# A change to a kernel

A Trainium2 kernel in raw Bass. Each change is traced through the code before it is run; then its result is given, and at the end why.

## The inputs

From the reference program:

~~~python
D_MODEL = 1024
BATCH = 1
SEQ = 512
DEPTH = 1
CHUNK = 64
Q_BLOCK = 128
FOX_HEADS = D_MODEL // 128
FOX_HD = 64
FOX_W = FOX_HEADS * FOX_HD
ML_HEADS = 4
ML_HD = D_MODEL // 8
ML_W = ML_HEADS * ML_HD
CONV_K = 4
N_MEM = 256
X_HEADS = 4
X_HD = D_MODEL // X_HEADS
D_FF = 4 * D_MODEL
N_BRANCH = 2
EPS = 1e-6
SPLIT_SIZES = (FOX_W, FOX_W, FOX_W, FOX_HEADS,
               2 * ML_W, ML_W, ML_W, ML_HEADS, ML_HEADS,
               N_BRANCH * D_MODEL)
IN_WIDTH = sum(SPLIT_SIZES)
SPLIT_POINTS = tuple(int(s) for s in np.cumsum(SPLIT_SIZES)[:-1])
kernel_name = "hybrid_fox_mlstm_gated_trunk"
_drawn_inputs = setup_inputs
def setup_inputs(seed: int = 0) -> dict:
    key = jax.random.key(seed)
    ks = jax.random.split(key, 32)
    f32 = jnp.float32
    def nrm(k, shape, fan_in):
        return jax.random.normal(k, shape, f32) * (fan_in ** -0.5)
    def gain(k, shape):
        return 1.0 + 0.02 * jax.random.normal(k, shape, f32)
    return {
        "x": jax.random.normal(ks[0], (BATCH, SEQ, D_MODEL), f32),
        "mem": jax.random.normal(ks[1], (BATCH, N_MEM, D_MODEL), f32),
        "norm_mix": gain(ks[2], (DEPTH, D_MODEL)),
        "norm_xattn": gain(ks[3], (DEPTH, D_MODEL)),
        "norm_mem": gain(ks[4], (DEPTH, D_MODEL)),
        "norm_mlp": gain(ks[5], (DEPTH, D_MODEL)),
        "w_in": nrm(ks[6], (DEPTH, D_MODEL, IN_WIDTH), D_MODEL),
        "b_fox_f": jax.random.uniform(ks[7], (DEPTH, FOX_HEADS), f32, 2.0, 5.0),
        "b_mlstm_i": 0.1 * jax.random.normal(ks[8], (DEPTH, ML_HEADS), f32),
        "b_mlstm_f": jax.random.uniform(ks[9], (DEPTH, ML_HEADS), f32, 3.0, 6.0),
        "b_gate": 0.01 * jax.random.normal(ks[10], (DEPTH, N_BRANCH * D_MODEL), f32),
        "conv_w": nrm(ks[11], (DEPTH, CONV_K, 2 * ML_W), CONV_K),
        "conv_b": 0.01 * jax.random.normal(ks[12], (DEPTH, 2 * ML_W), f32),
        "mlstm_norm": gain(ks[13], (DEPTH, ML_W)),
        "w_up_fox": nrm(ks[14], (DEPTH, FOX_W, D_MODEL), FOX_W),
        "w_up_mlstm": nrm(ks[15], (DEPTH, ML_W, D_MODEL), ML_W),
        "w_mix_out": nrm(ks[16], (DEPTH, D_MODEL, D_MODEL), D_MODEL),
        "w_xq": nrm(ks[17], (DEPTH, D_MODEL, D_MODEL), D_MODEL),
        "w_xkv": nrm(ks[18], (DEPTH, D_MODEL, 2 * D_MODEL), D_MODEL),
        "w_xo": nrm(ks[19], (DEPTH, D_MODEL, D_MODEL), D_MODEL),
        "w_mlp_in": nrm(ks[20], (DEPTH, D_MODEL, D_FF), D_MODEL),
        "w_mlp_out": nrm(ks[21], (DEPTH, D_FF, D_MODEL), D_FF),
        "norm_final": gain(ks[22], (D_MODEL,)),
    }
def setup_inputs(seed=0):
    import zlib
    import numpy as np
    out = dict(_drawn_inputs(seed))
    spreads = {}
    factors = {'norm_mix': 4.647,
     'norm_xattn': 8.0,
     'norm_mem': 8.0,
     'norm_mlp': 9.179,
     'b_mlstm_i': 64.0,
     'b_gate': 8.0,
     'conv_b': 24.327,
     'mlstm_norm': 8.0,
     'norm_final': 22.46}
    for name, (base, spread) in spreads.items():
        noise = np.random.default_rng([zlib.crc32(name.encode()), seed]).standard_normal(out[name].shape)
        drawn = base * np.exp(spread * noise) if base else spread * noise
        out[name] = __import__('jax').numpy.asarray(drawn.astype(out[name].dtype))
    for name, factor in factors.items():
        out[name] = (out[name] * factor).astype(out[name].dtype)
    return out
~~~

## The kernel

This version passes the check below. Parts that the changes do not touch are left out, as marked.

~~~python
from contextlib import ExitStack
import concourse.bass as bass
from concourse import mybir
F32 = mybir.dt.float32
F32R = mybir.dt.float32r
BF16 = mybir.dt.bfloat16
I32 = mybir.dt.int32
ALU = mybir.AluOpType
ACT = mybir.ActivationFunctionType
AX_X = mybir.AxisListType.X
P = 128
TOK = 512
NT = TOK // P
DM = 1024
KT = DM // P
FF = 4 * DM
MEM = 256
FOX_HEADS, FOX_HD = 8, 64
ML_HEADS, ML_HD = 4, 128
X_HEADS, X_HD = 4, 256
HALF_W = 512
CONV_K = 4
EPS = 1e-6
HIDE = -1e30
C_FQ, C_FK, C_FV, C_FF = 0, 512, 1024, 1536
C_MQ, C_MK, C_MV, C_MO, C_MI, C_GF, C_GM = 1544, 2056, 2568, 3080, 3592, 3600, 4624
RING = 12
LOT = 4
STAGES = 2
HEAD_AHEAD = 3
N_FOX = FOX_HEADS * NT
N_ML = ML_HEADS * NT
N_X = X_HEADS * NT
ML0, X0 = N_FOX, N_FOX + N_ML
KB = 1024
def make_units():
    u = [
        ("fox_v", "w_in", 0, KT, C_FV, NT),
        ("fox_q", "w_in", 0, KT, C_FQ, 4),
        ("fox_k", "w_in", 0, KT, C_FK, 4),
        ("conv_q", "w_in", 0, KT, C_MQ, 4),
        ("conv_k", "w_in", 0, KT, C_MK, 4),
        ("ml_v", "w_in", 0, KT, C_MV, NT),
        ("ml_o", "w_in", 0, KT, C_MO, 4),
        ("gate_fox0", "w_in", 0, KT, C_GF, 4),
        ("gate_ml0", "w_in", 0, KT, C_GM, 4),
        ("gate_fox1", "w_in", 0, KT, C_GF + HALF_W, 4),
        ("up_fox0", "w_up_fox", 0, 4, 0, 4),
        ("up_ml0", "w_up_mlstm", 0, 4, 0, 4),
        ("gate_ml1", "w_in", 0, KT, C_GM + HALF_W, 4),
        ("up_fox1", "w_up_fox", 0, 4, HALF_W, 4),
        ("up_ml1", "w_up_mlstm", 0, 4, HALF_W, 4),
        ("mix0", "w_mix_out", 0, KT, 0, NT),
# ... lines 54 to 71 left out
UNITS = make_units()
UNIT = {u[0]: n for n, u in enumerate(UNITS)}
SLAB0 = [sum(u[3] for u in UNITS[:n]) for n in range(len(UNITS) + 1)]
GROUP0 = [sum(u[5] for u in UNITS[:n]) for n in range(len(UNITS) + 1)]
def make_halves():
    halves = []
    for n, u in enumerate(UNITS):
        cs, groups = range(u[3] // 4), range(u[5])
        if u[0] == "mlp_in0":
            halves += [(n, j, c, 0, TOK - P) for j in (0, 1) for c in cs]
            halves += [(n, j, c, TOK - P, TOK) for j in (0, 1) for c in cs]
            groups = groups[2:]
        width = MEM if u[0].startswith("mem_k") else TOK
        halves += [(n, j, c, 0, width) for j in groups for c in cs]
    return halves
HALVES = make_halves()
HALF_AT = {h[:3]: i for i, h in enumerate(HALVES)}
FIRST_HALF = {h[0]: i for i, h in reversed(list(enumerate(HALVES)))}
def group_end(n, j):
    return HALF_AT[(n, j, UNITS[n][3] // 4 - 1)] + 1
def kind(n):
    return UNITS[n][0].rstrip("0123456789")
def order(n):
    return int(UNITS[n][0][len(kind(n)):] or 0)
def by_tokens(n):
    return kind(n) in ("fox_v", "ml_v", "mix", "mem_v", "x_out", "mlp_out")
def free_after(pair):
    s = 2 * pair + 1 - RING
    if s < 0:
        return -1
    n = max(i for i in range(len(UNITS)) if SLAB0[i] <= s)
    return HALF_AT[(n, UNITS[n][5] - 1, (s - SLAB0[n]) // 4)]
def make_steps():
    steps = []
    at = {}
    def before(h, *what):
        at.setdefault(h, ([], []))[0].extend(what)
    def after(h, *what):
        at.setdefault(h, ([], []))[1].extend(what)
    def first(name):
        return FIRST_HALF[UNIT[name]]
    steps += [("norm", 0), ("split_weights", 0), ("norm_turn", 0), ("norm_split", 0), ("split_weights", 1),
              ("norm", 1), ("split_weights", 2), ("split_weights", 3)]
    after(1, ("norm_turn", 1), ("norm_split", 1), ("norm", 2))
    after(2, ("norm_turn", 2), ("norm_split", 2), ("norm", 3))
    after(4, ("norm_turn", 3), ("norm_split", 3), ("split_weights", 4), ("split_weights", 5))
    before(first("fox_q") + 2, ("parameters", 0))
    before(first("fox_q") + 6, ("gates", 0))
    after(first("fox_q") + 6, ("gate_rows", 0))
    before(first("fox_k"), ("gate_turn", 0))
    before(first("conv_q") - 4, ("decay", 0))
    h0 = first("conv_q")
    place = [h0 + t + (2 if t >= ML0 else 0) for t in range(X0)]
    for t in range(X0):
        before(place[t] + 4, ("values", t))
    for t in range(X0):
        before(place[t] + 2, ("turn", t))
    for t in range(X0):
        if t == 0:
            before(place[t], ("head_split", 0))
        before(place[t], ("scores", t))
        after(place[t], ("probs", t))
    for t in range(X0):
        after(place[t] + 2, ("turned", t))
    for h in range(1, FOX_HEADS):
        after(place[NT * h] - HEAD_AHEAD, ("head_split", h))
    for c in range(KT):
        g = group_end(UNIT["conv_q" if c < 4 else "conv_k"], c % 4) - 1
        after(g + 1, ("conv_tanh", c))
        after(g + 2, ("conv_silu", c))
    for t in range(2 * NT - 1, ML0, 2 * NT):
        after(place[t] + 4, ("fox_split", t // (2 * NT)))
    for h in range(ML_HEADS):
        w = place[ML0 + NT * h + NT - 1] + 4
        after(w, ("ml_quotient", h))
        after(w + 1, ("ml_squares", h))
        after(w + 2, ("ml_norm", h))
        before(w + 4, ("ml_turn", h))
        after(w + 4, ("ml_split", h))
    before(first("up_ml0"), ("load_residual", 0))
    for m in range(4):
        after(first("up_fox1") + m, ("merge_split", m))
    for m in range(4, KT):
        after(first("up_ml1") + m - 4, ("merge_split", m))
    h = first("mix0")
    for i in range(MEM // P):
        after(h + 2 * i + 2, ("norm", NT + i))
        after(h + 2 * i + 4, ("norm_turn", NT + i), ("norm_split", NT + i))
    for unit, n0, last in (("mix1", NT + 2, 5), ("x_out1", 2 * NT + 2, 3)):
        n = UNIT[unit]
        for i in range(NT):
            g = group_end(n, i) - 1
            after(g, ("norm", n0 + i))
            after(g + (2 if i < NT - 1 else last), ("norm_turn", n0 + i), ("norm_split", n0 + i))
    n = UNIT[f"mlp_out{2 * FF // DM - 1}"]
    for i in range(NT):
        after(group_end(n, i) - 1, ("norm", 3 * NT + 2 + i), ("store", i))
    hx = first("x_q1")
    for t in range(N_X):
        w = hx + t if t < N_X // 2 else hx + N_X // 2 + 5 * (t - N_X // 2) // 8
        before(w + 1, ("turn", X0 + t))
        after(w + 1, ("turned", X0 + t))
        before(w, ("scores", X0 + t))
        after(w, ("probs", X0 + t))
    for h, w in enumerate((first("mem_v1"), first("mem_v1") + 1, first("x_out0"), first("x_out0"))):
        before(w, ("x_values", h))
        after(w, ("x_split", h))
    pairs = {}
    for pair in range(RING // 2, SLAB0[-1] // 2):
        f = free_after(pair)
        n = max(i for i in range(len(UNITS)) if SLAB0[i] <= 2 * pair)
        need = FIRST_HALF[n] + (2 * pair - SLAB0[n]) // 4
        pairs.setdefault(max(f, min(f + 1 + pair % 2, need - 2)), []).append(pair)
    for i, (n, j, c, *_) in enumerate(HALVES):
        b, a = at.pop(i, ([], []))
        steps += b + [("half", i)]
        steps += [("split_weights", p) for p in pairs.get(i, []) if p % 4 >= 2]
        soon = [x for x in a if x[0] in ("probs", "turned", "conv_tanh", "conv_silu", "split_weights")]
        steps += soon
        if c == UNITS[n][3] // 4 - 1 and HALF_AT[(n, j, c)] == i:
            steps.append(("take", GROUP0[n] + j))
        steps += [x for x in a if x not in soon]
        steps += [("split_weights", p) for p in pairs.get(i, []) if p % 4 < 2]
    assert not at, at
    return steps
def trunk(nc, x, mem, norm_mix, norm_xattn, norm_mem, norm_mlp, w_in, b_fox_f, b_mlstm_i, b_mlstm_f,
# ... lines 198 to 202 left out
    with ExitStack() as ctx:
        def sem(name):
            return ctx.enter_context(nc.semaphore(name))
        def sb(name, shape, dt=F32):
            return ctx.enter_context(nc.sbuf_tensor(name, shape, dt))
# ... lines 208 to 239 left out
        def at(name, kb, shape, dt=F32):
            return nc.alloc_sbuf_tensor_at(name, shape, dt, offset=a0 + int(kb * KB))
        A1 = 96
        act1_hi, act1_lo = at("act1_hi", A1, [P, KT, TOK], F32R), at("act1_lo", A1 + 16, [P, KT, TOK], F32R)
        fox_q, fox_k, fox_v = (at(n, 8 * i, [P, 4, TOK]) for i, n in enumerate(("fox_q", "fox_k", "fox_v")))
        ml_q, ml_k, ml_v = (at(n, 24 + 8 * i, [P, 4, TOK]) for i, n in enumerate(("ml_q", "ml_k", "ml_v")))
        yf_hi, yf_lo = at("yf_hi", 0, [P, 4, TOK], F32R), at("yf_lo", 8, [P, 4, TOK], F32R)
# ... lines 247 to 257 left out
        gate_f = at("gate_f", 70.5, [P, KT, TOK])
        q_pair, k_pair = at("q_pair", 70.5, [P, 2, TOK], F32R), at("k_pair", 74.5, [P, 2, TOK], F32R)
        k_low = at("k_low", 78.5, [P, 2, TOK], F32R)
        ml_th = at("ml_th", 86.5, [P, 4, TOK])
        w16 = at("w16", 94.5, [P, KT, 16])
        w16_hi, w16_lo = at("w16_hi", 95, [P, KT, 16], F32R), at("w16_lo", 95.5, [P, KT, 16], F32R)
        upto = at("upto", 84, [P, P])
        beyond = at("beyond", 84.5, [P, P])
        minus1 = at("minus1", 85, [P, P])
        ones = at("ones", 85.5, [P, P])
        x_tok = at("x_tok", 24, [P, NT, DM])
        scaled = at("scaled", 72, [P, 2, DM])
        row_a = at("row_a", 80, [P, DM])
        row_b = at("row_b", 92, [P, DM])
        act2_hi, act2_lo = at("act2_hi", 0, [P, KT, TOK], F32R), at("act2_lo", 16, [P, KT, TOK], F32R)
        mem_k = at("mem_k", 32, [P, KT, MEM])
        h_tok = at("h_tok", 40, [P, NT, DM])
        mem_hi, mem_lo = at("mem_hi", 56, [P, KT, MEM], F32R), at("mem_lo", 64, [P, KT, MEM], F32R)
        mem_v = at("mem_v", 84, [P, MEM // P, DM])
        mem_tok = at("mem_tok", 86.5, [P, MEM // P, DM])
        x_prob = at("x_prob", 72, [P, 2, MEM])
        x_q = at("x_q", A1, [P, KT, TOK])
        x_prob_t = at("x_prob_t", A1 + 16, [P, X_HEADS, MEM // P, TOK])
        relu = at("relu", 56, [P, 2, TOK])
        relu2 = at("relu2", 60, [P, 2, TOK])
        result = at("result", 72, [P, 2, DM])
        bank = [ctx.enter_context(nc.psum_tensor(f"bank{i}", [P, 512], F32)) for i in range(8)]
        s_x = sem("s_x")
        s_xt = [sem(f"s_x{i}") for i in range(NT)]
        s_small = sem("s_small")
        s_const = sem("s_const")
        s_mem = sem("s_mem")
        s_residual = sem("s_residual")
        s_row_x, s_row_a, s_row_b = sem("s_row_x"), sem("s_row_a"), sem("s_row_b")
        s_param, s_pturned = sem("s_param"), sem("s_pturned")
        s_lot = [sem(f"s_lot{i}") for i in range(STAGES)]
        s_high = sem("s_high")
        s_low = sem("s_low")
        s_half = sem("s_half")
        s_taken = [sem("s_taken0"), sem("s_taken1")]
        s_squares, s_scaled, s_nturn = sem("s_squares"), sem("s_scaled"), sem("s_nturn")
        s_nhigh, s_nlow = sem("s_nhigh"), sem("s_nlow")
        s_w16h, s_w16 = sem("s_w16h"), sem("s_w16")
        s_grows, s_gturn = sem("s_grows"), sem("s_gturn")
        s_gate = sem("s_gate")
        s_gabs, s_gexp, s_gln, s_forget = sem("s_gabs"), sem("s_gexp"), sem("s_gln"), sem("s_forget")
        s_rows, s_dhigh, s_dlow, s_sums = sem("s_rows"), sem("s_dhigh"), sem("s_dlow"), sem("s_sums")
        s_score, s_peak, s_exp, s_prob = sem("s_score"), sem("s_peak"), sem("s_exp"), sem("s_prob")
        s_headh, s_headl = sem("s_headh"), sem("s_headl")
        s_pturn, s_pt, s_value = sem("s_pturn"), sem("s_pt"), sem("s_value")
        s_yfh, s_yfl = sem("s_yfh"), sem("s_yfl")
        s_emt, s_hm = sem("s_emt"), sem("s_hm")
        s_numer = sem("s_numer")
        s_mturn, s_mgate, s_ymh, s_yml = sem("s_mturn"), sem("s_mgate"), sem("s_ymh"), sem("s_yml")
        s_conv_u = sem("s_conv_u")
        s_acc, s_tanh, s_silu = sem("s_acc"), sem("s_tanh"), sem("s_silu")
        s_merged, s_merh, s_merl = sem("s_merged"), sem("s_merh"), sem("s_merl")
        s_xv, s_oh, s_ol = sem("s_xv"), sem("s_oh"), sem("s_ol")
        s_relu, s_relu2, s_ah, s_al = sem("s_relu"), sem("s_relu2"), sem("s_ah"), sem("s_al")
        s_result = sem("s_result")
        s_out = [sem("s_out0"), sem("s_out1")]
        s_chain = sem("s_chain")
        s_prep = sem("s_prep")
        block = ctx.enter_context(nc.Block())
        def taken(eng, g):
            eng.wait_ge(s_taken[g % 2], g // 2 + 1)
        def group_done(eng, g):
            n = max(i for i in range(len(UNITS)) if GROUP0[i] <= g)
            eng.wait_ge(s_half, group_end(n, g - GROUP0[n]))
        def unit_done(eng, name):
            n = UNIT[name]
            eng.wait_ge(s_half, group_end(n, UNITS[n][5] - 1))
        def task(t):
            h, i = (t // NT, t % NT) if t < ML0 else ((t - ML0) // NT, t % NT)
            return h, i, P * (i + 1)
        def head_rows(h):
            lower, upper = slice(0, FOX_HD), slice(FOX_HD, P)
            return (lower, upper) if h % 2 == 0 else (upper, lower)
        def x_bank(h, d):
            return bank[(6 if h < X_HEADS - 1 else 2) + d]
        def decay_at(i):
            return P * i * (i + 1) // 2
        n_norm = 3 * NT + 2
        def norm_source(n):
            if n < NT:
                return x_tok[:, n, :]
            if n < NT + 2:
                return mem_tok[:, n - NT, :]
            return h_tok[:, (n - NT - 2) % NT, :]
        def norm_gains(n):
            return ((row_a, s_row_x, 1), (row_a, s_row_a, 1), (row_b, s_row_b, 1), (row_a, s_row_a, 2),
                    (row_b, s_row_b, 2))[0 if n < NT else 1 if n < NT + 2 else 2 + (n - NT - 2) // NT]
        def norm_target(n, b):
            ks = slice(4 * b, 4 * b + 4)
            if n < NT:
                return act1_hi[:, ks, P * n:P * n + P], act1_lo[:, ks, P * n:P * n + P]
            if n < NT + 2:
                i = n - NT
                return mem_hi[:, ks, P * i:P * i + P], mem_lo[:, ks, P * i:P * i + P]
            i = (n - NT - 2) % NT
            if n < 2 * NT + 2:
                return act2_hi[:, ks, P * i:P * i + P], act2_lo[:, ks, P * i:P * i + P]
            return act1_hi[:, ks, P * i:P * i + P], act1_lo[:, ks, P * i:P * i + P]
        @block.sync
        def _(sp):
            def load_x(i):
                sp.dma_start(x_tok[:, i, :], x[P * i:P * i + P, :]).then_inc(s_xt[i], 16)
# ... lines 365 to 393 left out
            def fill(ins):
                nonlocal n
                ins.then_inc(s_const, 1)
                n += 1
# ... lines 398 to 424 left out
            def small(dst, src):
                nonlocal n_small
                with nc.allow_non_contiguous_dma(reason="small parameters"):
                    pool.dma_start(dst, src, allow_slow_non_contiguous=True).then_inc(s_small, 16)
                n_small += 1
# ... lines 430 to 442 left out
            def load_row(row, gains, s):
                pool.dma_start(row[:], gains.partition_broadcast(P)).then_inc(s, 16)
# ... lines 445 to 451 left out
        def _(act):
            def copy(dst, src, **k):
                return act.activation(dst, src, ACT.Copy, **k)
            def high_weights(pair):
                lot = pair // 2
                act.wait_ge(s_lot[lot % STAGES], 16 * (lot // STAGES + 1))
                f = free_after(pair)
                if f >= 0:
                    act.wait_ge(s_half, f + 1)
                r = (2 * pair) % RING
                copy(w_hi[:, r:r + 2, :], stage[:, lot % STAGES, 2 * (pair % 2):2 * (pair % 2) + 2, :])\
                    .then_inc(s_high, 1)
            def take(g):
                n = max(i for i in range(len(UNITS)) if GROUP0[i] <= g)
                j, k, b = g - GROUP0[n], kind(n), bank[g % 2]
                free = s_taken[g % 2]
                if k in ("fox_q", "up_fox", "up_ml", "mix", "x_out", "mlp_out"):
                    return
                group_done(act, g)
                if k == "fox_k":
                    copy(fox_k[:, j, :], b[:]).then_inc(free, 1)
                elif k == "fox_v":
                    copy(fox_v[:, j, :], b[:]).then_inc(free, 1)
                elif k == "ml_v":
                    copy(ml_v[:, j, :], b[:]).then_inc(free, 1)
                elif k in ("conv_q", "conv_k"):
                    c = j + (4 if k == "conv_k" else 0)
                    if c == 0:
                        act.wait_ge(s_const, N_CONST)
                    if c >= 2:
                        act.wait_ge(s_acc, c - 1)
                    copy(conv_u[:, c % 2, 3:3 + TOK], b[:]).then_inc(s_conv_u, 1)
                    if c >= 2:
                        act.wait_ge(s_silu, c - 1)
# ... lines 486 to 500 left out
                elif k == "mem_k":
                    copy(mem_k[:, 4 * order(n) + j, :], b[:, 0:MEM]).then_inc(free, 1)
                elif k == "x_q":
                    act.activation(x_q[:, 4 * order(n) + j, :], b[:], ACT.Copy, scale=X_HD ** -0.5).then_inc(free, 1)
                elif k == "mem_v":
                    copy(mem_v[:, j, HALF_W * order(n):HALF_W * (order(n) + 1)], b[:]).then_inc(free, 1)
                elif k == "mlp_in":
                    a = 4 * order(n) + j
# ... lines 509 to 511 left out
                    act.wait_ge(s_relu2, a + 1)
                    copy(act2_hi[:, a % KT, :], relu2[:, a % 2, :]).then_inc(s_ah, 1)
            def norm(n):
                if n < NT:
                    act.wait_ge(s_xt[n], 16)
                elif n < NT + 2:
                    act.wait_ge(s_mem, 16)
                else:
                    i = (n - NT - 2) % NT
                    u = ("mix1", "x_out1", f"mlp_out{2 * FF // DM - 1}")[(n - NT - 2) // NT]
                    taken(act, GROUP0[UNIT[u]] + i)
                if 2 <= n < n_norm + 2:
                    act.wait_ge(s_scaled, n - 1 if n < n_norm else n_norm)
# ... lines 525 to 532 left out
            for step, n in steps:
                if step == "split_weights":
                    high_weights(n)
                elif step == "take":
                    take(n)
                elif step == "norm":
                    norm(n)
                elif step == "norm_split":
                    for b in range(2):
                        act.wait_ge(s_nturn, 2 * n + b + 1)
                        copy(norm_target(n, b)[0],
                             bank[2 + 2 * (n % 2) + b][:].rearrange("p (k t) -> p k t", k=4)).then_inc(s_nhigh, 1)
                elif step == "conv_tanh":
                    act.wait_ge(s_acc, n + 1)
                    act.activation(conv_th[:, n % 2, :], conv_acc[:, n % 2, :], ACT.Tanh).then_inc(s_tanh, 1)
                elif step == "gate_rows":
                    act.wait_ge(s_gate, 1)
                    copy(gate_rows[:], bank[6][0:16, :]).then_inc(s_grows, 1)
                elif step == "gate_turn":
                    act.wait_ge(s_gabs, 1)
                    act.activation(soft16[:, 1], soft16[:, 0], ACT.Exp, scale=-1.0).then_inc(s_gexp, 1)
                    act.wait_ge(s_gexp, 1)
                    act.activation(soft16[:, 2], soft16[:, 1], ACT.Ln, bias=1.0).then_inc(s_gln, 1)
                elif step == "decay":
                    for i in range(NT):
                        act.wait_ge(s_rows, i + 1)
                        copy(decay[0:rows, decay_at(i):decay_at(i + 1)], bank[2 + i][0:rows, 0:P * (i + 1)])\
                            .then_inc(s_dhigh, 1)
                elif step == "head_split":
                    if n == 0:
                        for u in ("fox_q", "fox_k"):
                            taken(act, GROUP0[UNIT[u] + 1] - 1)
                            taken(act, GROUP0[UNIT[u] + 1] - 2)
                    if n >= 2:
                        act.wait_ge(s_score, NT * (n - 1))
                    own, other = head_rows(n)
                    copy(q_pair[own, n % 2, :], fox_q[own, n // 2, :]).then_inc(s_headh, 1)
                    copy(k_pair[own, n % 2, :], fox_k[own, n // 2, :]).then_inc(s_headh, 1)
                    copy(k_pair[other, n % 2, :], fox_k[own, n // 2, :]).then_inc(s_headh, 1)
                elif step == "probs" and n < ML0:
                    _, _, keys = task(n)
                    act.wait_ge(s_peak, n + 1)
                    if n >= 2:
                        act.wait_ge(s_pturn, n - 1)
                    act.activation(prob[:, n % 2, 0:keys], bank[2 + n % 2][:, 0:keys], ACT.Exp,
                                   bias=peak[:, n % 2:n % 2 + 1], accum_out=total[:, n % 2:n % 2 + 1])\
                        .then_inc(s_exp, 1)
                elif step == "probs" and n < X0:
                    _, _, keys = task(n)
                    act.wait_ge(s_peak, n + 1)
                    act.wait_ge(s_prob, n)
                    act.activation(dwt[:, 0:keys], bank[2 + n % 2][:, 0:keys], ACT.Exp,
                                   bias=ml_m[:, n % 2, 1:2]).then_inc(s_exp, 1)
                elif step == "probs":
                    act.wait_ge(s_peak, n + 1)
                    if n - X0 >= 2:
                        act.wait_ge(s_pturn, n - 1)
                    act.activation(x_prob[:, n % 2, :], bank[2 + n % 2][:, 0:MEM], ACT.Exp,
                                   bias=peak[:, n % 2:n % 2 + 1], accum_out=total[:, n % 2:n % 2 + 1])\
                        .then_inc(s_exp, 1)
                elif step == "turned" and n < X0:
                    _, _, keys = task(n)
# ... lines 595 to 597 left out
                    src = bank[4 + n % 2] if n < ML0 else bank[4]
                    copy(prob_t[:, n % 2, 0:keys], src[:, 0:keys]).then_inc(s_pt, 1)
                elif step == "turned":
                    h, i = (n - X0) // NT, n % NT
                    act.wait_ge(s_pturn, n + 1)
                    copy(x_prob_t[:, h, :, P * i:P * i + P],
                         bank[4 + n % 2][:, 0:MEM].rearrange("p (k t) -> p k t", k=2)).then_inc(s_pt, 1)
                elif step == "fox_split":
                    act.wait_ge(s_value, 2 * NT * (n + 1))
                    copy(yf_hi[:, n, :], bank[6 + n % 2][:]).then_inc(s_yfh, 1)
                elif step == "ml_quotient":
                    act.wait_ge(s_prob, ML0 + NT * (n + 1))
# ... lines 610 to 620 left out
                elif step == "x_split":
                    for d in range(2):
                        act.wait_ge(s_xv, 2 * n + d + 1)
                        copy(act2_hi[:, 2 * n + d, :], x_bank(n, d)[:]).then_inc(s_oh, 1)
        @block.vector
        def _(dve):
            links = [0]
            def link(ins):
                links[0] += 1
                ins.then_inc(s_chain, 1)
                dve.wait_ge(s_chain, links[0])
            def inverse_root(dst, val, half, tmp):
                link(dve.tensor_scalar(tmp.bitcast(I32), val.bitcast(I32), 1, None, ALU.arith_shift_right))
                link(dve.tensor_scalar(dst.bitcast(I32), tmp.bitcast(I32), -1.0, float(0x5F3759DF), ALU.mult, ALU.add))
                for _ in range(3):
                    if dst.shape[1] == 1:
                        link(dve.scalar_tensor_tensor(tmp, dst, half, dst, ALU.mult, ALU.mult))
                    else:
                        link(dve.tensor_tensor(tmp, dst, dst, ALU.mult))
                        link(dve.tensor_tensor(tmp, tmp, half, ALU.mult))
                    link(dve.scalar_tensor_tensor(dst, tmp, 1.5, dst, ALU.add, ALU.mult))
            def mean_square(val, half, squares, width):
                link(dve.tensor_scalar(val, squares, 1.0 / width, EPS, ALU.mult, ALU.add))
                link(dve.tensor_scalar(half, squares, -0.5 / width, -0.5 * EPS, ALU.mult, ALU.add))
            def low_weights(pair):
                dve.wait_ge(s_high, pair + 1)
                lot, r = pair // 2, (2 * pair) % RING
                src = stage[:, lot % STAGES, 2 * (pair % 2):2 * (pair % 2) + 2, :]
                dve.tensor_tensor(w_lo[:, r:r + 2, :], src, w_hi[:, r:r + 2, :].bitcast(F32), ALU.subtract)\
                   .then_inc(s_low, 1)
            def take(g):
                n = max(i for i in range(len(UNITS)) if GROUP0[i] <= g)
                j, k, b = g - GROUP0[n], kind(n), bank[g % 2]
                free = s_taken[g % 2]
                if k == "fox_q":
                    group_done(dve, g)
                    dve.tensor_scalar(fox_q[:, j, :], b[:], FOX_HD ** -0.5, None, ALU.mult).then_inc(free, 1)
                elif k in ("conv_q", "conv_k"):
                    c = j + (4 if k == "conv_k" else 0)
                    u, acc = conv_u[:, c % 2, :], conv_acc[:, c % 2, :]
                    taken(dve, g)
                    for q in range(CONV_K - 1):
                        ins = dve.scalar_tensor_tensor(acc, u[:, q:q + TOK], conv_taps[:, c, q:q + 1], acc,
# ... lines 664 to 667 left out
                elif k == "up_fox":
                    group_done(dve, g)
                    t = 4 * order(n) + j
                    taken(dve, GROUP0[UNIT[f"gate_fox{order(n)}"]] + j)
                    dve.scalar_tensor_tensor(gate_f[:, t, :], gate_f[:, t, :], 1.0, b[:], ALU.add, ALU.mult)\
                       .then_inc(free, 1)
                elif k == "up_ml":
                    group_done(dve, g)
                    t = 4 * order(n) + j
                    taken(dve, GROUP0[UNIT[f"gate_ml{order(n)}"]] + j)
                    dve.scalar_tensor_tensor(gate_m[:, j, :], gate_m[:, j, :], 1.0, b[:], ALU.add, ALU.mult)\
                       .then_inc(free, 1)
                    taken(dve, g)
                    taken(dve, GROUP0[UNIT[f"up_fox{order(n)}"]] + j)
                    dve.tensor_tensor(gate_f[:, t, :], gate_f[:, t, :], gate_m[:, j, :], ALU.add)\
                       .then_inc(s_merged, 1)
                elif k in ("mix", "x_out", "mlp_out"):
# ... lines 685 to 688 left out
                    elif k == "x_out":
                        taken(dve, GROUP0[UNIT[f"mix{c}"]] + j)
                    elif order(n) < 2:
                        taken(dve, GROUP0[UNIT[f"x_out{c}"]] + j)
                    else:
                        taken(dve, GROUP0[UNIT[f"mlp_out{order(n) - 2}"]] + j)
                    dst = h_tok[:, j, HALF_W * c:HALF_W * (c + 1)]
                    dve.tensor_tensor(dst, b[:], dst, ALU.add).then_inc(free, 1)
                elif k == "mlp_in":
                    a = 4 * order(n) + j
                    taken(dve, g)
                    if a >= 2:
                        dve.wait_ge(s_al, a - 1)
# ... lines 702 to 704 left out
                    dve.tensor_tensor(act2_lo[:, a % KT, :], relu2[:, a % 2, :],
                                      act2_hi[:, a % KT, :].bitcast(F32), ALU.subtract).then_inc(s_al, 1)
            def silu(c):
                dst = ml_q[:, c, :] if c < 4 else ml_k[:, c - 4, :]
                dve.wait_ge(s_tanh, c + 1)
                dve.scalar_tensor_tensor(dst, conv_th[:, c % 2, :], 1.0, conv_acc[:, c % 2, :], ALU.add, ALU.mult)\
                   .then_inc(s_silu, 1)
            def norm(n):
                st = stat[:, n % 2, :]
                dve.wait_ge(s_squares, n + 1)
                mean_square(st[:, 1:2], st[:, 3:4], st[:, 0:1], DM)
                inverse_root(st[:, 2:3], st[:, 1:2], st[:, 3:4], st[:, 4:5])
                row, s_row, loads = norm_gains(n)
                dve.wait_ge(s_row, 16 * loads)
                dst, done = (scaled, s_scaled) if n < n_norm else (result, s_result)
                dve.scalar_tensor_tensor(dst[:, n % 2, :], norm_source(n), st[:, 2:3], row[:],
                                         ALU.mult, ALU.mult).then_inc(done, 1)
            h3, g3 = (v[:].rearrange("p (i e) -> p i e", i=NT) for v in (ml_h, ml_h2))
            for step, n in steps:
                if step == "split_weights":
                    low_weights(n)
                elif step == "take":
                    take(n)
                elif step == "norm":
                    norm(n)
                elif step == "norm_split":
                    for b in range(2):
                        hi, lo = norm_target(n, b)
                        dve.wait_ge(s_nhigh, 2 * n + b + 1)
                        src = bank[2 + 2 * (n % 2) + b][:].rearrange("p (k t) -> p k t", k=4)
                        dve.tensor_tensor(lo, src, hi.bitcast(F32), ALU.subtract).then_inc(s_nlow, 1)
                elif step == "parameters":
                    dve.wait_ge(s_pturned, 1)
                    dve.tensor_scalar(param[:], bank[6][:, 0:n_param], 0.5, None, ALU.mult).then_inc(s_prep, 1)
                    dve.wait_ge(s_small, 16 * N_SMALL)
                    link(dve.tensor_copy(w16_hi[:], w16[:]))
                    dve.tensor_tensor(w16_lo[:], w16[:], w16_hi[:].bitcast(F32), ALU.subtract).then_inc(s_w16, 1)
                elif step == "conv_silu":
                    silu(n)
                elif step == "gate_turn":
                    dve.wait_ge(s_gturn, 1)
                    b16 = bias16[:].unsqueeze(1).to_broadcast([P, NT, 16])
                    link(dve.tensor_tensor(gate16[:], bank[7][:, 0:16 * NT].rearrange("p (i g) -> p i g", g=16),
                                           b16, ALU.add))
                    f = gate16[:, :, 0:rows]
                    dve.scalar_tensor_tensor(soft16[:, 0], f, -1.0, f, ALU.mult, ALU.max).then_inc(s_gabs, 1)
                    dve.wait_ge(s_gln, 1)
                    link(dve.tensor_scalar(soft16[:, 1], f, -1.0, 0.0, ALU.mult, ALU.max))
                    link(dve.tensor_tensor(forget[:], soft16[:, 1], soft16[:, 2], ALU.add))
                    dve.wait_ge(s_const, N_CONST)
                    dve.tensor_copy(enter[:, :, FOX_HEADS:rows], gate16[:, :, rows:16]).then_inc(s_forget, 1)
                elif step == "decay":
                    for i in range(NT):
                        dve.wait_ge(s_dhigh, i + 1)
                        dve.tensor_tensor(decay[32:32 + rows, decay_at(i):decay_at(i + 1)],
                                          bank[2 + i][0:rows, 0:P * (i + 1)],
                                          decay[0:rows, decay_at(i):decay_at(i + 1)].bitcast(F32),
                                          ALU.subtract).then_inc(s_dlow, 1)
                    dve.wait_ge(s_sums, 1)
                    link(dve.tensor_scalar(c_tile[:], bank[6][:, 0:NT * rows].rearrange("p (i g) -> p i g", i=NT),
                                           -1.0, None, ALU.mult))
                    link(dve.tensor_scalar(c_all[:], bank[6][:, 64:64 + NT * rows].rearrange("p (i g) -> p i g", i=NT),
                                           -1.0, None, ALU.mult))
                elif step == "head_split":
                    own, other = head_rows(n)
                    dve.wait_ge(s_headh, 3 * n + 1)
                    dve.tensor_tensor(q_pair[other, n % 2, :], fox_q[own, n // 2, :],
                                      q_pair[own, n % 2, :].bitcast(F32), ALU.subtract).then_inc(s_headl, 1)
                    dve.wait_ge(s_headh, 3 * n + 2)
                    dve.tensor_tensor(k_low[own, n % 2, :], fox_k[own, n // 2, :],
                                      k_pair[own, n % 2, :].bitcast(F32), ALU.subtract).then_inc(s_headl, 1)
                elif step == "probs" and (n < ML0 or n >= X0):
                    keys = task(n)[2] if n < ML0 else MEM
                    i2 = n % 2
                    dve.wait_ge(s_score, n + 1)
                    dve.tensor_reduce(peak[:, i2:i2 + 1], bank[2 + i2][:, 0:keys], AX_X, ALU.max, negate=True)\
                       .then_inc(s_peak, 1)
                    dve.wait_ge(s_exp, n + 1)
                    link(dve.reciprocal(inv[:, i2:i2 + 1], total[:, i2:i2 + 1]))
                    p = prob[:, i2, 0:keys] if n < ML0 else x_prob[:, i2, :]
                    dve.tensor_scalar(p, p, inv[:, i2:i2 + 1], None, ALU.mult).then_inc(s_prob, 1)
                elif step == "probs":
                    h, i, keys = task(n)
                    i2, row = n % 2, FOX_HEADS + task(n)[0]
                    dve.wait_ge(s_score, n + 1)
                    link(dve.tensor_reduce(ml_m[:, i2, 0:1], bank[2 + i2][:, 0:keys], AX_X, ALU.max))
                    link(dve.scalar_tensor_tensor(ml_top[:, h, i:i + 1], ml_m[:, i2, 0:1], c_tile[:, i, row:row + 1],
                                                  c_all[:, i, row:row + 1], ALU.add, ALU.max))
                    dve.tensor_tensor(ml_m[:, i2, 1:2], c_tile[:, i, row:row + 1], ml_top[:, h, i:i + 1],
                                      ALU.subtract).then_inc(s_peak, 1)
                    dve.wait_ge(s_exp, n + 1)
                    dve.wait_ge(s_pturn, n - 1)
                    dve.tensor_tensor_reduce(prob[:, i2, 0:keys], bank[5][:, 0:keys], dwt[:, 0:keys],
                                             ML_HD ** -0.5, 0.0, ALU.mult, ALU.add,
                                             ml_den[:, h, i:i + 1]).then_inc(s_prob, 1)
                elif step == "fox_split":
                    dve.wait_ge(s_yfh, n + 1)
                    dve.tensor_tensor(yf_lo[:, n, :], bank[6 + n % 2][:], yf_hi[:, n, :].bitcast(F32), ALU.subtract)\
                       .then_inc(s_yfl, 1)
                elif step == "ml_quotient":
# ... lines 805 to 827 left out
                elif step == "ml_split":
# ... lines 829 to 832 left out
                    dve.scalar_tensor_tensor(ym_lo[:, n, :], ml_h2[:], ml_gain[:, n:n + 1],
                                             ym_hi[:, n, :].bitcast(F32), ALU.mult, ALU.subtract).then_inc(s_yml, 1)
                elif step == "merge_split":
                    dve.wait_ge(s_merh, n + 1)
                    dve.scalar_tensor_tensor(act1_lo[:, n, :], gate_f[:, n, :], 0.5, act1_hi[:, n, :].bitcast(F32),
                                             ALU.mult, ALU.subtract).then_inc(s_merl, 1)
                elif step == "x_split":
                    for d in range(2):
                        dve.wait_ge(s_oh, 2 * n + d + 1)
                        dve.tensor_tensor(act2_lo[:, 2 * n + d, :], x_bank(n, d)[:],
                                          act2_hi[:, 2 * n + d, :].bitcast(F32), ALU.subtract).then_inc(s_ol, 1)
        @block.tensor
        def _(pe):
# ... lines 846 to 867 left out
            def half(i):
                n, j, c, col, end = HALVES[i]
                nk, g, name = UNITS[n][3], GROUP0[n] + j, kind(n)
                hi, lo = sources.get(name, (act1_hi, act1_lo))
                if c == 0 and g >= 2:
                    taken(pe, g - 2)
                dst = bank[g % 2][:, col:end]
                for k in range(4 * c, 4 * c + 4):
# ... lines 876 to 894 left out
            def norm_turn(n):
                pe.wait_ge(s_scaled, n + 1)
                if n == 0:
                    pe.wait_ge(s_const, N_CONST)
                if n >= 2:
                    pe.wait_ge(s_nlow, 2 * (n - 1))
                for b in range(2):
                    for q in range(4):
                        k = 4 * b + q
                        ins = pe.transpose(bank[2 + 2 * (n % 2) + b][:, P * q:P * q + P],
                                           scaled[:, n % 2, P * k:P * k + P], ident[:])
                    ins.then_inc(s_nturn, 1)
            def gates():
                pe.wait_ge(s_w16, 1)
                pe.wait_ge(s_nlow, 2 * NT)
                pe.wait_ge(s_prep, 1)
                for k in range(KT):
                    for q, (a, w) in enumerate(((act1_hi, w16_hi), (act1_hi, w16_lo), (act1_lo, w16_hi))):
                        ins = pe.matmul(bank[6][0:16, :], w[:, k, :], a[:, k, :],
                                        start=(k == 0 and q == 0), stop=(k == KT - 1 and q == 2))
                ins.then_inc(s_gate, 1)
# ... lines 916 to 921 left out
                        for u in range(j, max(i, j + 1)):
                            m = upto if j == i else beyond if u == j else minus1
                            ins = pe.matmul(dst, forget[:, u, :], m[:], start=False, stop=(u == max(i, j + 1) - 1))
                    ins.then_inc(s_rows, 1)
                for i in range(NT):
                    pe.matmul(bank[6][:, rows * i:rows * i + rows], upto[:], forget[:, i, :], start=True, stop=True)
                for i in range(NT):
                    for u in range(i + 1):
                        ins = pe.matmul(bank[6][:, 64 + rows * i:64 + rows * i + rows],
                                        (upto if u == i else ones)[:], forget[:, u, :],
                                        start=(u == 0), stop=(u == i))
                ins.then_inc(s_sums, 1)
            def scores(t):
                h, i, keys = task(t)
                if t == 0:
                    pe.wait_ge(s_dlow, NT)
                if t >= 2:
                    pe.wait_ge(s_exp, t - 1)
                s = bank[2 + t % 2]
                cols = slice(decay_at(i), decay_at(i) + keys)
                if t < ML0:
                    own, _ = head_rows(h)
                    if i == 0:
                        pe.wait_ge(s_headh, 3 * (h + 1))
                        pe.wait_ge(s_headl, 2 * (h + 1))
                    pe.matmul(s[:, 0:keys], q_pair[:, h % 2, P * i:P * i + P], k_pair[:, h % 2, 0:keys],
                              start=True, stop=False)
                    pe.matmul(s[:, 0:keys], q_pair[own, h % 2, P * i:P * i + P], k_low[own, h % 2, 0:keys],
                              start=False, stop=False)
                    pe.matmul(s[:, 0:keys], pick[:, h, :], decay[:, cols], start=False, stop=False)
                else:
                    if t == ML0:
                        pe.wait_ge(s_silu, KT)
                        pe.wait_ge(s_pt, ML0)
                    pe.wait_ge(s_prob, t)
                    pe.matmul(bank[5][:, 0:keys], ml_q[:, h, P * i:P * i + P], ml_k[:, h, 0:keys],
                              start=True, stop=True)
                    pe.matmul(s[:, 0:keys], pick[:, FOX_HEADS + h, :], decay[:, cols], start=True, stop=False)
                pe.matmul(s[:, P * i:keys], ident_b[:], hide_b[:], start=False, stop=True).then_inc(s_score, 1)
            def x_scores(t):
                h, i = (t - X0) // NT, t % NT
                if h % 2 == 0 and i == 0:
                    n = UNIT[f"x_q{h // 2}"]
                    taken(pe, GROUP0[n] + 3)
                    taken(pe, GROUP0[n] + 2)
                    pe.wait_ge(s_nlow, 2 * (2 * NT + 2))
                pe.wait_ge(s_exp, t - 1)
                for d in range(2):
                    ins = pe.matmul(bank[2 + t % 2][:, 0:MEM], x_q[:, 2 * h + d, P * i:P * i + P],
                                    mem_k[:, 2 * h + d, :], start=(d == 0), stop=(d == 1))
                ins.then_inc(s_score, 1)
            def turn(t):
                pe.wait_ge(s_prob, t + 1)
                if t < X0:
                    keys, src = task(t)[2], prob[:, t % 2, :]
                    dst = bank[4 + t % 2] if t < ML0 else bank[4]
                    pe.wait_ge(s_pt, t if t >= ML0 else t - 1) if t >= 2 else None
                else:
                    keys, src, dst = MEM, x_prob[:, t % 2, :], bank[4 + t % 2]
                    pe.wait_ge(s_pt, t - 1)
                for j in range(keys // P):
                    ins = pe.transpose(dst[:, P * j:P * j + P], src[:, P * j:P * j + P], ident[:])
                ins.then_inc(s_pturn, 1)
            def values(t):
                h, i, _ = task(t)
                pe.wait_ge(s_pt, t + 1)
                if t < ML0:
                    pair, r = h // 2, FOX_HD * (h % 2)
                    if t == 0:
                        taken(pe, GROUP0[UNIT["fox_v"] + 1] - 1)
                        taken(pe, GROUP0[UNIT["fox_v"] + 1] - 2)
                    if pair >= 2:
                        pe.wait_ge(s_yfl, pair - 1)
# ... lines 995 to 998 left out
                else:
                    if h < 2:
                        pe.wait_ge(s_yfl, 3 + h)
                    else:
                        pe.wait_ge(s_mgate, h - 1)
                    taken(pe, GROUP0[UNIT["ml_v"] + 1] - 1)
                    taken(pe, GROUP0[UNIT["ml_v"] + 1] - 2)
                    for j in range(i + 1):
                        ins = pe.matmul(bank[6 + h % 2][:, P * i:P * i + P], prob_t[:, t % 2, P * j:P * j + P],
                                        ml_v[:, j, ML_HD * h:ML_HD * (h + 1)], start=(j == 0), stop=(j == i))
                ins.then_inc(s_value, 1)
            def ml_turn(h):
                pe.wait_ge(s_hm, h + 1)
                for i in range(NT):
                    ins = pe.transpose(bank[6 + h % 2][:, P * i:P * i + P], ml_h[:, P * i:P * i + P], ident[:])
                ins.then_inc(s_mturn, 1)
            def x_values(h):
                pe.wait_ge(s_pt, X0 + NT * (h + 1))
                n = UNIT[f"mem_v{h // 2}"]
                taken(pe, GROUP0[n] + 1)
                taken(pe, GROUP0[n])
                if 0 < h < X_HEADS - 1:
                    pe.wait_ge(s_ol, 2 * h)
# ... lines 1022 to 1058 left out
N_SMALL = 6
N_CONST = 18
_INS = ["x", "mem", "norm_mix", "norm_xattn", "norm_mem", "norm_mlp", "w_in", "b_fox_f", "b_mlstm_i",
        "b_mlstm_f", "b_gate", "conv_w", "conv_b", "mlstm_norm", "w_up_fox", "w_up_mlstm", "w_mix_out",
        "w_xq", "w_xkv", "w_xo", "w_mlp_in", "w_mlp_out", "norm_final"]
def kernel(**inputs):
# ... lines 1065 to 1069 left out
    for name in _INS:
# ... lines 1071 to 1074 left out
        args.append(nc.dram_tensor(f"in_{name}", a.shape, F32, kind="ExternalInput").ap())
    args.append(nc.dram_tensor("out_0", (TOK, DM), F32, kind="ExternalOutput").ap())
# ... lines 1077 to 1080 left out
~~~

## The check

Each version is built for the chip and then run in the instruction-level simulator with its race detector on. The run must end, and the outputs must be finite and agree with the reference within bounds. A version can fail by a data race, a semaphore race, a deadlock, NaN or inf, wrong values, a read of memory that it has not written, or a refusal by the build. The simulator fills memory that was never written with NaN and refuses most reads of bytes that still belong to an earlier tile. The race detector takes semaphore waits and drains, with what follows from them, as order. Queue order serves between TensorE's matmuls and transposes, except in the row-tile case below; on another engine it does not order a compute instruction's write after an earlier compute instruction's read, whatever the distance. It also counts as data races, when nothing orders them, two engines on one PSUM bank and 32-partition quadrant, reads included; two matmuls from different row tiles of one tiling mode into one bank and quadrant; and two Pool instructions in which different Q7 cores both read or both write the same 16 partitions, the cores being counted from each operand's start partition. A wait on an engine's compute instruction covers its earlier compute instructions. Most reads of SBUF or PSUM bytes last written under another tensor's name are refused, padding included.

## Change 1, to the kernel above

~~~diff
--- before.py
+++ after.py
@@ -27,7 +27,7 @@
 RING = 12
 LOT = 4
 STAGES = 2
-HEAD_AHEAD = 3
+Q_AHEAD, K_AHEAD = 3, 2
 N_FOX = FOX_HEADS * NT
 N_ML = ML_HEADS * NT
 N_X = X_HEADS * NT
@@ -128,13 +128,14 @@
         before(place[t] + 2, ("turn", t))
     for t in range(X0):
         if t == 0:
-            before(place[t], ("head_split", 0))
+            before(place[t] - 1, ("q_split", 0), ("k_split", 0))
         before(place[t], ("scores", t))
         after(place[t], ("probs", t))
     for t in range(X0):
         after(place[t] + 2, ("turned", t))
     for h in range(1, FOX_HEADS):
-        after(place[NT * h] - HEAD_AHEAD, ("head_split", h))
+        after(place[NT * h] - Q_AHEAD, ("q_split", h))
+        after(place[NT * h] - K_AHEAD, ("k_split", h))
     for c in range(KT):
         g = group_end(UNIT["conv_q" if c < 4 else "conv_k"], c % 4) - 1
         after(g + 1, ("conv_tanh", c))
@@ -148,7 +149,6 @@
         after(w + 2, ("ml_norm", h))
         before(w + 4, ("ml_turn", h))
         after(w + 4, ("ml_split", h))
-    before(first("up_ml0"), ("load_residual", 0))
     for m in range(4):
         after(first("up_fox1") + m, ("merge_split", m))
     for m in range(4, KT):
@@ -165,7 +165,7 @@
             after(g + (2 if i < NT - 1 else last), ("norm_turn", n0 + i), ("norm_split", n0 + i))
     n = UNIT[f"mlp_out{2 * FF // DM - 1}"]
     for i in range(NT):
-        after(group_end(n, i) - 1, ("norm", 3 * NT + 2 + i), ("store", i))
+        after(group_end(n, i) - 1, ("norm", 3 * NT + 2 + i))
     hx = first("x_q1")
     for t in range(N_X):
         w = hx + t if t < N_X // 2 else hx + N_X // 2 + 5 * (t - N_X // 2) // 8
@@ -282,7 +282,6 @@
         relu2 = at("relu2", 60, [P, 2, TOK])
         result = at("result", 72, [P, 2, DM])
         bank = [ctx.enter_context(nc.psum_tensor(f"bank{i}", [P, 512], F32)) for i in range(8)]
-        s_x = sem("s_x")
         s_xt = [sem(f"s_x{i}") for i in range(NT)]
         s_small = sem("s_small")
         s_const = sem("s_const")
@@ -297,13 +296,13 @@
         s_taken = [sem("s_taken0"), sem("s_taken1")]
         s_squares, s_scaled, s_nturn = sem("s_squares"), sem("s_scaled"), sem("s_nturn")
         s_nhigh, s_nlow = sem("s_nhigh"), sem("s_nlow")
-        s_w16h, s_w16 = sem("s_w16h"), sem("s_w16")
+        s_w16 = sem("s_w16")
         s_grows, s_gturn = sem("s_grows"), sem("s_gturn")
         s_gate = sem("s_gate")
         s_gabs, s_gexp, s_gln, s_forget = sem("s_gabs"), sem("s_gexp"), sem("s_gln"), sem("s_forget")
         s_rows, s_dhigh, s_dlow, s_sums = sem("s_rows"), sem("s_dhigh"), sem("s_dlow"), sem("s_sums")
+        s_qh, s_ql, s_kh, s_kl = sem("s_qh"), sem("s_ql"), sem("s_kh"), sem("s_kl")
         s_score, s_peak, s_exp, s_prob = sem("s_score"), sem("s_peak"), sem("s_exp"), sem("s_prob")
-        s_headh, s_headl = sem("s_headh"), sem("s_headl")
         s_pturn, s_pt, s_value = sem("s_pturn"), sem("s_pt"), sem("s_value")
         s_yfh, s_yfl = sem("s_yfh"), sem("s_yfl")
         s_emt, s_hm = sem("s_emt"), sem("s_hm")
@@ -558,17 +557,19 @@
                         act.wait_ge(s_rows, i + 1)
                         copy(decay[0:rows, decay_at(i):decay_at(i + 1)], bank[2 + i][0:rows, 0:P * (i + 1)])\
                             .then_inc(s_dhigh, 1)
-                elif step == "head_split":
+                elif step in ("q_split", "k_split"):
+                    u = UNIT["fox_q" if step == "q_split" else "fox_k"]
                     if n == 0:
-                        for u in ("fox_q", "fox_k"):
-                            taken(act, GROUP0[UNIT[u] + 1] - 1)
-                            taken(act, GROUP0[UNIT[u] + 1] - 2)
+                        taken(act, GROUP0[u + 1] - 1)
+                        taken(act, GROUP0[u + 1] - 2)
                     if n >= 2:
                         act.wait_ge(s_score, NT * (n - 1))
                     own, other = head_rows(n)
-                    copy(q_pair[own, n % 2, :], fox_q[own, n // 2, :]).then_inc(s_headh, 1)
-                    copy(k_pair[own, n % 2, :], fox_k[own, n // 2, :]).then_inc(s_headh, 1)
-                    copy(k_pair[other, n % 2, :], fox_k[own, n // 2, :]).then_inc(s_headh, 1)
+                    if step == "q_split":
+                        copy(q_pair[own, n % 2, :], fox_q[own, n // 2, :]).then_inc(s_qh, 1)
+                    else:
+                        copy(k_pair[own, n % 2, :], fox_k[own, n // 2, :]).then_inc(s_kh, 1)
+                        copy(k_pair[other, n % 2, :], fox_k[own, n // 2, :]).then_inc(s_kh, 1)
                 elif step == "probs" and n < ML0:
                     _, _, keys = task(n)
                     act.wait_ge(s_peak, n + 1)
@@ -765,14 +766,16 @@
                                            -1.0, None, ALU.mult))
                     link(dve.tensor_scalar(c_all[:], bank[6][:, 64:64 + NT * rows].rearrange("p (i g) -> p i g", i=NT),
                                            -1.0, None, ALU.mult))
-                elif step == "head_split":
+                elif step == "q_split":
                     own, other = head_rows(n)
-                    dve.wait_ge(s_headh, 3 * n + 1)
+                    dve.wait_ge(s_qh, n + 1)
                     dve.tensor_tensor(q_pair[other, n % 2, :], fox_q[own, n // 2, :],
-                                      q_pair[own, n % 2, :].bitcast(F32), ALU.subtract).then_inc(s_headl, 1)
-                    dve.wait_ge(s_headh, 3 * n + 2)
+                                      q_pair[own, n % 2, :].bitcast(F32), ALU.subtract).then_inc(s_ql, 1)
+                elif step == "k_split":
+                    own, other = head_rows(n)
+                    dve.wait_ge(s_kh, 2 * n + 1)
                     dve.tensor_tensor(k_low[own, n % 2, :], fox_k[own, n // 2, :],
-                                      k_pair[own, n % 2, :].bitcast(F32), ALU.subtract).then_inc(s_headl, 1)
+                                      k_pair[own, n % 2, :].bitcast(F32), ALU.subtract).then_inc(s_kl, 1)
                 elif step == "probs" and (n < ML0 or n >= X0):
                     keys = task(n)[2] if n < ML0 else MEM
                     i2 = n % 2
@@ -942,8 +945,9 @@
                 if t < ML0:
                     own, _ = head_rows(h)
                     if i == 0:
-                        pe.wait_ge(s_headh, 3 * (h + 1))
-                        pe.wait_ge(s_headl, 2 * (h + 1))
+                        pe.wait_ge(s_ql, h + 1)
+                        pe.wait_ge(s_kh, 2 * (h + 1))
+                        pe.wait_ge(s_kl, h + 1)
                     pe.matmul(s[:, 0:keys], q_pair[:, h % 2, P * i:P * i + P], k_pair[:, h % 2, 0:keys],
                               start=True, stop=False)
                     pe.matmul(s[:, 0:keys], q_pair[own, h % 2, P * i:P * i + P], k_low[own, h % 2, 0:keys],
~~~

### Trace

1. The diff in order.
   - Constants: `HEAD_AHEAD` becomes `Q_AHEAD, K_AHEAD = 3, 2`.
   - `make_steps`: `head_split` 0 becomes `q_split` 0 and `k_split` 0, moved from before half `place[0]` to before half `place[0] - 1`. For h = 1 to 7 the split becomes two steps, placed after `place[4h] - 3` and `place[4h] - 2`.
   - The `load_residual` and `store` steps are removed.
   - Semaphores: `s_x`, `s_w16h`, `s_headh`, `s_headl` go; `s_qh`, `s_ql`, `s_kh`, `s_kl` come.
   - ScalarE: two branches write `q_pair` and `k_pair`, with waits on `s_taken` for one unit each.
   - VectorE: two branches write the low part of `q_pair` and `k_low`.
   - TensorE: `scores` waits on `s_ql`, `s_kh`, `s_kl`.

2. Removed names. No printed line uses `HEAD_AHEAD`, `s_x`, `s_w16h`, `s_headh` or `s_headl` after the change. The x loads use `s_xt[i]`, and VectorE's `parameters` step signals `s_w16`. No printed engine branch answers `load_residual` or `store`; the sync engine's later lines are left out, so its use of steps is not shown.

3. Semaphore counts of the new split. Each `q_split` adds 1 to `s_qh` and 1 to `s_ql`. Each `k_split` adds 2 to `s_kh` and 1 to `s_kl`.
   - Head 0: VectorE waits `s_qh` ≥ 1 and `s_kh` ≥ 1; `scores(0)` waits `s_ql` ≥ 1, `s_kh` ≥ 2, `s_kl` ≥ 1.
   - Head 4: VectorE waits `s_qh` ≥ 5 and `s_kh` ≥ 9; TensorE waits `s_ql` ≥ 5, `s_kh` ≥ 10, `s_kl` ≥ 5.
   - Head 7: the TensorE waits are 8, 16, 8, the final totals.
   
   Is the missing TensorE wait on `s_qh` a hole? The high half of `q_pair` is written by ScalarE, VectorE waits for it with `dve.wait_ge(s_qh, n + 1)`, and only then signals `s_ql`. The wait on `s_ql` therefore carries it.

4. Buffer reuse for the later heads. Both ScalarE branches keep `act.wait_ge(s_score, NT * (n - 1))` for n ≥ 2. For n = 2 that is 4, so all four score groups of head 0 have finished before slot 0 is overwritten. VectorE's writes follow `s_qh` and `s_kh`, which are raised after that wait. With `K_AHEAD = 2`, head 2's `k_split` follows half `place[8] - 2 = h0 + 6`, still ahead of `scores(8)` at h0 + 8. `scores(3)`, which raises `s_score` to 4, stands at h0 + 3. No cycle arises there. Head 1: q after h0 + 1, k after h0 + 2, scores at h0 + 4, with no reuse wait needed.

5. First user of the `q_pair` bytes. `q_pair` covers 70.5 to 74.5 KiB from the base and `scaled` covers 72 to 80. Does the move bring a write over a live `scaled`? The transposes for norm 3 raise `s_nturn` to 8, and ScalarE's `norm_split` 3 waits `s_nturn` ≥ 8 long before, in the `fox_v` region. That overlap closes.

6. Positions for head 0. `place[0] = h0 + 0`, where `h0 = first("conv_q")`. The unit order is `fox_v`, `fox_q`, `fox_k`, `conv_q`. Each has `KT` = 8 slabs, so `u[3] // 4` = 2 halves per group, and 4 groups, giving 8 halves:
   - `fox_v`: halves 0 to 7, groups 0 to 3
   - `fox_q`: halves 8 to 15, groups 4 to 7
   - `fox_k`: halves 16 to 23, groups 8 to 11
   - `conv_q`: starts at half 24, group 12
   
   So `place[0] - 1` is half 23, which is `fox_k` with j = 3, c = 1.

7. Emission order around half 23. The loop does `steps += b + [("half", i)]`, then the optional weight splits and `soon`, then `steps.append(("take", GROUP0[n] + j))` when c is the last chunk. At i = 23, c = 1 = 8 // 4 - 1, so the list reads: `q_split` 0, `k_split` 0, `half` 23, possible splits, `take` 11. ScalarE, VectorE and TensorE walk this list in this order.

8. What does ScalarE wait for in these steps? `q_split` 0 with `u = UNIT["fox_q"]` calls `taken` for groups 7 and 6: `s_taken[1]` ≥ 4 and `s_taken[0]` ≥ 4. VectorE raises these in `take(7)` and `take(6)`, after halves 15 and 13. They are met, and the `q_pair` copy runs.

9. `k_split` 0 has `u = UNIT["fox_k"]`, `GROUP0[u + 1]` = 12. It calls `taken(act, 11)`, which is `eng.wait_ge(s_taken[1], 11 // 2 + 1)`, that is `s_taken[1]` ≥ 6. The increments up to here come from groups 1, 3, 5, 7, 9: five in all. The sixth belongs to group 11.

10. Who gives the sixth? In ScalarE's `take`, `if k == "fox_k": copy(fox_k[:, j, :], b[:]).then_inc(free, 1)`. That is the same engine, at step `take` 11, which stands after `k_split` 0 in its own stream. Could a later group supply it instead? Group 13 is also odd, but its `conv_q` bank copy is a ScalarE instruction later still, so its bank cannot be released while ScalarE is stopped. VectorE's printed `take` does nothing for `fox_k`. The Trainium skill's page on PSUM states that the ScalarE queue is strict FIFO, and a wait there holds back everything issued behind it. ScalarE stands at `s_taken[1]` ≥ 6 with value 5, for ever.

11. Contrast with the old place: before half 24 the split came after `take` 11 in the list, so the same wait looked back at finished work. Moving it one half earlier crosses exactly that take.

12. The other engines. TensorE can finish half 23 and go on to `scores(0)`, which waits `s_kh` ≥ 2 while `s_kh` stays 0. VectorE completes `q_split` 0 and stops in `k_split` 0 at `s_kh` ≥ 1. Neither can raise `s_taken[1]` for group 11. No printed line raises it elsewhere.

13. Could another fault be met earlier? `q_split` 0 writes `q_pair` under its own name, with partitions from `head_rows(0)`: 0 to 63 and 64 to 127. VectorE's two tensor inputs both use `own`, so they start in the same quadrant. The new operands match the old ones in form. Nothing printed before the stop is unordered. The removed `store` and `load_residual` steps could matter only later, if at all.

14. Forecast: the counts and reuse waits for heads 1 to 7 hold, but ScalarE's wait for group 11 precedes its own copy of group 11 on every schedule. The run is expected to stop there in a deadlock, before any output is written.

Verdict before the run: it deadlocks (chance of passing: 2 in 100).

### Result

The version deadlocked.

~~~text
DeadlockException: Deadlock detected!
simulate(): machine quiescent with 17 timeline(s) still parked — deadlock:
  core 0 I-130: parked on SemWait { wait: SyncWait { sync_type: semaphore, id: 116, ant_name: Some("s_low"), wait_mode: sem_ge_imm, wait_value: Some(16), wait_reg: None }, receive_overhead_ns: 0 }
  core 0 I-1918: parked on SemWait { wait: SyncWait { sync_type: semaphore, id: 139, ant_name: Some("s_kh"), wait_mode: sem_ge_imm, wait_value: Some(1), wait_reg: None }, receive_overhead_ns: 7 }
  core 0 I-317: parked on SemWait { wait: SyncWait { sync_type: semaphore, id: 147, ant_name: Some("s_value"), wait_mode: sem_ge_imm, wait_value: Some(48), wait_reg: None }, receive_overhead_ns: 8 }
[cut]
~~~

## Trying a fix

Step 9 found this fault. I-1918, at `s_kh` ≥ 1, is VectorE in `k_split` 0, as step 12 has it; `s_low` 16 and `s_value` 48 likely belong to left-out lines downstream. The message is cut. Only `k_split` 0 must follow `take` 11; `q_split` 0 may stay early.

~~~diff
--- before.py
+++ after.py
@@ -129,5 +129,6 @@
     for t in range(X0):
         if t == 0:
-            before(place[t] - 1, ("q_split", 0), ("k_split", 0))
+            before(place[t] - 1, ("q_split", 0))
+            before(place[t], ("k_split", 0))
         before(place[t], ("scores", t))
         after(place[t], ("probs", t))
~~~

With `k_split` 0 before half 24, `take` 11 has already supplied the sixth increment of `s_taken[1]`, and `scores(0)` still follows. `q_split` 0 needs only groups 6 and 7, and the `scaled` bytes under `q_pair` are finished by then. All new counts stay. The remaining risk is a left-out reader of the removed `load_residual` or `store` steps, which the deadlock could have hidden; it weighs little. Chance of passing: 91 in 100.

The patched version passed the check.

The run confirms that listing `k_split` 0 after `take` 11 ends the deadlock and that the check passes; the patched version was not run on a chip. The patch cures the fault and adds no wait. It gives up the half-step advance of `k_split` 0 and keeps that of `q_split` 0. The first try's words on `s_low` 16 and `s_value` 48 guess at left-out lines, as does the forecast's remaining risk. No other printed place needs mending.

## Why change 1 failed

The deciding rule is the code's own order: a wait at a step must be satisfiable by increments that come from earlier in the same engine's stream or from engines not held up by it. The Trainium skill's PSUM page adds that ScalarE's queue is strict FIFO. Before the change, the place of the split in front of half 24 gave that order; no semaphore did. A chip would hang as well (not run).

The trace in hindsight. The forecast before the run was right. Steps 7, 9 and 10 decided it and hold: `k_split` 0 is listed before `take` 11, and the increment it waits for is ScalarE's own. Step 12's VectorE stop is in the message. Its TensorE stop at `scores(0)` is not in the uncut part, though the printed order supports it. Step 2 left open the removed `load_residual` and `store` steps, because the sync engine's code is left out. The patched version passes with those removals still in place, so that doubt is settled for the check. Step 13 named no earlier fault, and none showed once the deadlock was gone.

To carry over. When a step list shared by in-order engines is edited to move a step earlier, recount each semaphore wait in that step at its new position, and check whether the increment it needs comes from a later instruction of the same engine, or from an engine that this wait holds up.
